# A change to a kernel

A Trainium2 kernel in raw Bass. Each change is traced through the code before it is run; then its result is given, and at the end why.

## The inputs

From the reference program:

~~~python
D_MODEL = 1024
BATCH = 1
SEQ = 512
DEPTH = 2
CHUNK = 64
N_MIXERS = 2
EPS = 1e-6
A_HEADS = 16
A_KV_HEADS = 4
A_GROUP = A_HEADS // A_KV_HEADS
A_HEAD_DIM = 64
A_WINDOW = 128
A_WIN_CHUNKS = A_WINDOW // CHUNK
A_BAND = A_WIN_CHUNKS * CHUNK
A_QKV_DIM = (A_HEADS + 2 * A_KV_HEADS) * A_HEAD_DIM
REL_BUCKETS = 32
REL_MAX_DIST = 128
B_HEADS = 4
B_KEY_DIM = D_MODEL // 2
B_VAL_DIM = D_MODEL
B_HK = B_KEY_DIM // B_HEADS
B_HV = B_VAL_DIM // B_HEADS
B_GATE_RANK = 16
B_GATE_NORM = 16.0
B_IN_DIM = 2 * B_KEY_DIM + 2 * B_VAL_DIM + B_GATE_RANK
D_FF = 2816
CONV_W = 3
N_A_LAYERS = (DEPTH + 1) // 2
N_B_LAYERS = DEPTH // 2
NEG = -1e30
kernel_name = "hybrid_swa_sink_gla_convffn"
_drawn_inputs = setup_inputs
def setup_inputs(seed: int = 0) -> dict:
    key = jax.random.key(seed)
    ks = jax.random.split(key, 20)
    f32 = jnp.float32
    nrm = lambda k, shape, scale: jax.random.normal(k, shape, f32) * scale
    return {
        "x": nrm(ks[0], (BATCH, SEQ, D_MODEL), 1.0),
        "mix_norm": 1.0 + nrm(ks[1], (DEPTH, D_MODEL), 0.05),
        "ffn_norm": 1.0 + nrm(ks[2], (DEPTH, D_MODEL), 0.05),
        "final_norm": 1.0 + nrm(ks[3], (D_MODEL,), 0.05),
        "rel_bias": nrm(ks[4], (REL_BUCKETS, A_HEADS), 0.5),
        "a_w_qkv": nrm(ks[5], (N_A_LAYERS, D_MODEL, A_QKV_DIM), D_MODEL ** -0.5),
        "a_sinks": nrm(ks[6], (N_A_LAYERS, A_HEADS), 0.5),
        "a_w_o": nrm(ks[7], (N_A_LAYERS, A_HEADS * A_HEAD_DIM, D_MODEL), (A_HEADS * A_HEAD_DIM) ** -0.5),
        "b_w_in": nrm(ks[8], (N_B_LAYERS, D_MODEL, B_IN_DIM), D_MODEL ** -0.5),
        "b_w_gate": nrm(ks[9], (N_B_LAYERS, B_GATE_RANK, B_KEY_DIM), B_GATE_RANK ** -0.5),
        "b_gate_bias": nrm(ks[10], (N_B_LAYERS, B_KEY_DIM), 0.1),
        "b_norm": 1.0 + nrm(ks[11], (N_B_LAYERS, B_HV), 0.05),
        "b_w_o": nrm(ks[12], (N_B_LAYERS, B_VAL_DIM, D_MODEL), B_VAL_DIM ** -0.5),
        "f_w_up": nrm(ks[13], (DEPTH, D_MODEL, 2 * D_FF), D_MODEL ** -0.5),
        "f_conv_w": nrm(ks[14], (DEPTH, CONV_W, D_FF), CONV_W ** -0.5),
        "f_conv_b": nrm(ks[15], (DEPTH, D_FF), 0.02),
        "f_w_down": nrm(ks[16], (DEPTH, D_FF, D_MODEL), D_FF ** -0.5),
    }
def setup_inputs(seed=0):
    import zlib
    import numpy as np
    out = dict(_drawn_inputs(seed))
    spreads = {}
    factors = {'a_sinks': 8.0, 'f_conv_b': 3.413}
    for name, (base, spread) in spreads.items():
        noise = np.random.default_rng([zlib.crc32(name.encode()), seed]).standard_normal(out[name].shape)
        drawn = base * np.exp(spread * noise) if base else spread * noise
        out[name] = __import__('jax').numpy.asarray(drawn.astype(out[name].dtype))
    for name, factor in factors.items():
        out[name] = (out[name] * factor).astype(out[name].dtype)
    return out
~~~

## The kernel

This version passes the check below. Parts that the changes do not touch are left out, as marked.

~~~python
from contextlib import ExitStack
import numpy as np
import concourse.bass as bass
from concourse import mybir
F32, F32R, U32 = mybir.dt.float32, mybir.dt.float32r, mybir.dt.uint32
ALU, ACT, AX = mybir.AluOpType, mybir.ActivationFunctionType, mybir.AxisListType
P = 128
T = 512
D = 1024
KT_D = D // P
FF = 2816
FT = FF // P
CHUNK = 64
# ... lines 14 to 20 left out
RANK = 16
# ... lines 22 to 25 left out
TH = T // 2
# ... lines 27 to 32 left out
UP = (UP0, UP1)
F0, PAIRS = (0, 12), (6, 5)
AL_COUNT = (0, 2 * PAIRS[0] + 1)
AL_LAYER = 2 * (PAIRS[0] + PAIRS[1]) + 2
# ... lines 37 to 41 left out
COUNT = {(4 * chunk + n, name): 28 * chunk + i + 1
# ... lines 43 to 48 left out
def trunk(nc, xT, gains, w_qkv, sinks, rel_bias, w_o, w_bin, w_ga, w_gate, b_norm, w_bo, w_up, conv_w, conv_b,
          w_down0, w_down1, onehot, ident, causal, causal_pair, out, bias_rows):
    with ExitStack() as ctx:
        place_at = [-(-nc.sbuf_base // 64) * 64]
        def place(name, shape, dt=F32, at=None):
            size = 4 * int(np.prod(shape[1:]))
            if at is None and dt == F32R:
                place_at[0] += (PHASE - place_at[0]) % ROW
            offset = place_at[0] if at is None else at
            if at is None:
                place_at[0] += -(-size // 64) * 64
            return nc.alloc_sbuf_tensor_at(name, shape, dt, offset=offset)
        def sem(name):
            return ctx.enter_context(nc.semaphore(name))
        place_at[0] += (PHASE - place_at[0]) % ROW
        XH = place("XH", [P, KT_D, T], F32R)
        XL = place("XL", [P, KT_D, T], F32R)
        weights_at = place_at[0]
        KIB = 1024
        WH, WL, WRAW = [], [], []
        for slot, at in enumerate((42, 50, 0, 8)):
            at = weights_at + at * KIB
# ... lines 71 to 73 left out
        DH, DL, DRAW = {}, {}, {}
        for slot, name in enumerate(("Z4", "Z3", "W22", "Z1", "W11", "Z2", "W12")):
            at = weights_at + 6 * slot * KIB
# ... lines 77 to 80 left out
        place_at[0] = weights_at + 58 * KIB
# ... lines 82 to 86 left out
        R = place("R", [P, T])
        STD = place("STD", [P, T])
        SS = place("SS", [P, T])
        Z3RAW = place("Z3RAW", [P, PAIRS[0] * P], at=place_at[0] - 8 * T)
        SQ = place("SQ", [P, 2, T])
        CV = place("CV", [P, 2, T], at=place_at[0] - 8 * T)
# ... lines 93 to 115 left out
        assert place_at[0] <= nc.sbuf_usable_end
        region = ffn_at
        place_at[0] = region
        half = 4 * PAIRS[0] * 7 * TH
        AH = place("AH", [P, PAIRS[0], 7, TH], F32R, at=region)
# ... lines 121 to 129 stand in the diff
        VT = place("VT", [P, 2, T])
        V = place("V", [P, 2, 4, KV * HD])
        QT = place("QT", [P, 2, NCH, 2 * CHUNK])
        SB = place("SB", [P, 2, 4, P])
        PB = place("PB", [P, 2, 4, P])
# ... lines 135 to 146 left out
        place_at[0] = region
# ... lines 148 to 159 left out
        place_at[0] = vtt_at = spare_at
# ... lines 161 to 170 left out
        PS = ctx.enter_context(nc.psum_tensor("PS", [P, 8, T], F32))
        raw_landed = [sem(f"raw_landed{s}") for s in range(SLOTS)]
        hi_ready, lo_ready = sem("hi_ready"), sem("lo_ready")
        unit_done = sem("unit_done")
# ... lines 175 to 184 left out
        bias_ready, k_dup = sem("bias_ready"), sem("k_dup")
        vt_done, v_copied = sem("vt_done"), sem("v_copied")
        scores_done, s_ready, max_ready = sem("scores_done"), sem("s_ready"), sem("max_ready")
        exp_done, p_ready, pt_done, pt_ready = sem("exp_done"), sem("p_ready"), sem("pt_done"), sem("pt_ready")
        pv_done, oh_ready, ol_ready = sem("pv_done"), sem("oh_ready"), sem("ol_ready")
# ... lines 190 to 196 stand in the diff
        c_copied, d_ready, e_ready, epr_ready = sem("c_copied"), sem("d_ready"), sem("e_ready"), sem("epr_ready")
        vtt_done, vv_ready = sem("vtt_done"), sem("vv_ready")
        kd_ready, ku_ready, am_zero = sem("kd_ready"), sem("ku_ready"), sem("am_zero")
        carried = sem("carried")
        a_done, am_ready, kut_done, kut_ready = sem("a_done"), sem("am_ready"), sem("kut_done"), sem("kut_ready")
        u_done, st_ready, o_done, o_ready = sem("u_done"), sem("st_ready"), sem("o_done"), sem("o_ready")
        hsum_ready, hms_done, hstd_ready = sem("hsum_ready"), sem("hms_done"), sem("hstd_ready")
# ... lines 204 to 212 stand in the diff
        last_sq_ready = sem("last_sq_ready")
        diag_ready, r_spread = sem("diag_ready"), sem("r_spread")
        gained, pool_fin = sem("gained"), sem("pool_fin")
        fin_ready, out_written = sem("fin_ready"), sem("out_written")
        block = ctx.enter_context(nc.Block())
        def down_cols(n):
            return PAIRS[n // 4 % 2] * P
# ... lines 220 to 227 stand in the diff
            return FT * (n // 8) + F0[n // 4 % 2] + 2 * PAIRS[n // 4 % 2]
        @block.sync
        def _(sp):
            def load(u, src):
                if u >= SLOTS:
                    sp.wait_ge(unit_done, u - SLOTS + 1)
                sp.dma_start(WRAW[u % SLOTS][:], src).then_inc(raw_landed[u % SLOTS], 16)
            def load_fifth(u, src):
                sp.wait_ge(hi_ready, u - SLOTS + 1)
                sp.dma_start(fifth[u][0][:], src).then_inc(raw_landed[0], 16)
            def load_all(u0, src, first, n):
                with sp.Fori(first, n - SLOTS + 1, SLOTS) as i:
                    for s in range(SLOTS):
                        sp.wait_ge(unit_done, i + (u0 + s - SLOTS + 1))
                        sp.dma_start(WRAW[s][:], src[bass.ds(i + s, 1)].rearrange("a p c -> p (a c)"))\
# ... lines 243 to 273 stand in the diff
                if r < 3:
                    sp.wait_ge(down_done, COUNT[n, "W11"])
# ... lines 276 to 284 stand in the diff
            def load_chunk(n0, src=None, next_unit=0):
                for n in range(n0, n0 + 4):
                    load_round(n, src, next_unit)
                if src is not None:
                    sp.wait_ge(down_done, COUNT[n0 + 3, "Z3"])
                    load(next_unit + 2, src[2])
                    sp.wait_ge(down_done, COUNT[n0 + 3, "W22"])
                    load(next_unit + 3, src[3])
            sp.dma_start(WRAW[0][:, 0:D // 2], w_qkv[0, :, 0:D // 2]).then_inc(first_landed, 16)
            sp.dma_start(X[:, 0:2], xT[:, 0:2]).then_inc(x_landed[0], 16)
            sp.dma_start(WRAW[0][:, D // 2:D], w_qkv[0, :, D // 2:D]).then_inc(raw_landed[0], 16)
            sp.dma_start(X[:, 2:4], xT[:, 2:4]).then_inc(x_landed[1], 16)
            sp.dma_start(X[:, 4:6], xT[:, 4:6]).then_inc(x_landed[2], 16)
            sp.dma_start(X[:, 6:8], xT[:, 6:8]).then_inc(x_landed[3], 16)
# ... lines 299 to 312 left out
            sp.wait_ge(vtt_done, 8)
            sp.wait_ge(kd_ready, 4)
            sp.wait_ge(ku_ready, 4)
# ... lines 316 to 323 left out
            for half, pieces in enumerate((((0, 3), (3, 5)), ((0, 1), (1, 3), (3, 5)))):
                tokens = slice(half * TH, (half + 1) * TH)
                for m0, m1 in pieces:
                    sp.wait_ge(fin_ready, DVE_TILES * half + m1)
                    sp.dma_start(out[:, m0:m1, tokens], X[:, m0:m1, tokens]).then_inc(out_written, 16)
                sp.wait_ge(pool_fin, (KT_D - DVE_TILES) * (half + 1))
                sp.dma_start(out[:, DVE_TILES:, tokens], X[:, DVE_TILES:, tokens]).then_inc(out_written, 16)
                sp.wait_ge(fin_ready, DVE_TILES * (half + 1))
                sp.dma_start(out[:, DVE_TILES - 1, tokens], X[:, DVE_TILES - 1, tokens]).then_inc(out_written, 16)
                stores += len(pieces) + 2
            sp.wait_ge(out_written, 16 * stores)
        @block.tensor
        def _(pe):
# ... lines 337 to 349 left out
            def unit(u, s, hi, lo, bank=None, banks=4, evacuated=None, **kw):
                pe.wait_ge(lo_ready, u + 1)
                if evacuated is not None:
                    pe.wait_ge(*evacuated)
                elif not isinstance(u, int) or u >= 4:
                    pe.wait_ge(unit_evac, u - banks + 1)
                product(s, s if bank is None else bank, hi, lo, range(KT_D), 0, **kw).then_inc(unit_done, 1)
# ... lines 357 to 359 left out
            def after_down(n, s):
                if s == 0:
                    pe.wait_ge(x_taken, COUNT[n, "W12"])
                if s == 1:
                    pe.wait_ge(x_taken, COUNT[n, "Z4"])
            def up_phase(layer, st, chunk):
                u0 = UP[layer] + 2 * F0[chunk]
                for j in range(SLOTS):
                    if chunk == 0:
                        unit(u0 + j, j, XH, XL, part_ready=(xl_ready, KT_D * st))
# ... lines 370 to 385 stand in the diff
                for kb in range(PAIRS[n // 4 % 2]):
                    if ready is not None:
                        pe.wait_ge(al_ready, ready(kb))
                    c = slice(kb * P, (kb + 1) * P)
                    for w, act_part in ((DH[name], AH), (DH[name], AL), (DL[name], AH)):
                        last = mm(PS[:, bank, 0:TH], w[:, c], act_part[:, kb, x],
                                  start=start and kb == 0 and w is DH[name] and act_part is AH,
                                  stop=kb == PAIRS[n // 4 % 2] - 1 and w is DL[name],
                                  skip_group_check=not start)
# ... lines 395 to 401 stand in the diff
            def w11(n, ready=None):
                if n % 4 >= 2:
                    pe.wait_ge(x_taken, COUNT[n - 2, "W22"])
                down_product(n, "W11", SETS[n % 2][0], True, ready)
            def w12(n, ready=None):
                if n % 4 == 1:
                    pe.wait_ge(unit_evac, chunk_end(n) - 2)
                if n % 4 >= 2:
                    pe.wait_ge(x_taken, COUNT[n - 2, "W12"])
                down_product(n, "W12", SETS[n % 2][1], True, ready)
            def z2(n, ready=None):
                pe.wait_ge(x_taken, COUNT[n, "W11"])
                down_product(n, "Z2", SETS[n % 2][0], False, ready)
            def z4(n):
                pe.wait_ge(x_taken, COUNT[n, "Z1"])
                down_product(n, "Z4", SETS[n % 2][2], False)
            def z3(n):
                pe.wait_ge(x_taken, COUNT[n, "Z2"])
                down_product(n, "Z3", SETS[n % 2][0], False)
            def w22(n):
                pe.wait_ge(x_taken, COUNT[n, "Z3"])
                down_product(n, "W22", SETS[n % 2][0], False)
            def down_phase(layer, chunk):
                n = 8 * layer + 4 * chunk
                parts = AL_LAYER * layer + AL_COUNT[chunk]
# ... lines 427 to 471 left out
            def scores(k):
# ... lines 473 to 481 left out
                for j in range(2):
                    for half in range(2):
                        q, keys = QT[:, g % 2, 2 * p + j], KT[:, g, half]
                        c = (2 * j + half) * P
                        first = max(2 * p - 1 + j, 0) * CHUNK
# ... lines 487 to 495 left out
            def values(k):
                g, p = divmod(k, 4)
                pe.wait_ge(pt_ready, k + 1)
                if k >= 1:
                    pe.wait_ge(ol_ready, k)
                for j in range(2):
                    for half in range(2):
                        last = mm(PS[64 * half:64 * half + 64, B7, j * P:(j + 1) * P],
                                  V[:, 1 - j if p else 0, p, g * HD:(g + 1) * HD], PT[:, k % 2, 2 * j + half],
                                  start=True, stop=True)
                last.then_inc(pv_done, 1)
# ... lines 507 to 597 left out
            def head_scores(h):
# ... lines 599 to 604 left out
                for p in range(4):
                    c = slice(p * P, (p + 1) * P)
                    mm(PS[:, B4, c], EN[:, h, c], EP[:, h, c], start=True, stop=True)
                    first, second = slice(p * P, p * P + CHUNK), slice(p * P + CHUNK, (p + 1) * P)
# ... lines 609 to 704 left out
        def _(act):
# ... lines 706 to 717 left out
            def x_hi(st, m):
                A(XH[:, m:m + 1, :], X[:, m:m + 1, :], ACT.Copy, scale=GAIN[:, st, m:m + 1]).then_inc(xh_ready, 1)
# ... lines 720 to 723 left out
            def x_tile(st, m, m_even=None):
                par = m % 2 if m_even is None else m_even
# ... lines 726 to 728 left out
                if st < 4:
                    A(XH[:, tile, :], X[:, tile, :], ACT.Copy, scale=GAIN[:, st, tile]).then_inc(xh_ready, 1)
                A(SQ[:, par:par + 1, :], X[:, tile, :], ACT.Square).then_inc(sq_ready, 1)
# ... lines 732 to 734 left out
            def gate_conv(layer, m, par):
                act.wait_ge(unit_evac, 2 * m + (UP[layer] + 2))
                tile = after_wait(m)
                A(CV[:, par], GS[:, par, 2:T + 2], ACT.Identity, bias=CONVB[:, layer, tile],
                  scale=CONVW[:, layer, tile, 2]).then_inc(c0_ready, 1)
            def gate_silu(layer, m, par):
                act.wait_ge(conv_ready, FT * layer + m + 1)
                A(CV[:, par], CV[:, par], ACT.Silu).then_inc(silu_ready, 1)
            def even_hi(layer, m, kb):
                act.wait_ge(t_ready, FT * layer + m + 1)
                pair = after_wait(kb)
                nc.scalar.copy(AH[:, pair, 0:2].rearrange("p o b t -> p (o b) t"), RW[:, 1:3]).then_inc(ah_ready, 1)
            def odd_hi(layer, m, kb):
                act.wait_ge(t_ready, FT * layer + m + 1)
# ... lines 749 to 766 stand in the diff
                def odd_step(i):
                    unit_hi(4 * i + (u0 + 5), 1, 16 * i + (4 * u0 + 32))
                    gate_conv(layer, 2 * i + (f0 + 1), 1)
                    even_hi(layer, 2 * i + f0, i)
                    gate_silu(layer, 2 * i + (f0 + 1), 1)
                    unit_hi(4 * i + (u0 + 6), 2, 16 * i + (4 * u0 + 32))
                hi_unit(u0 + 3)
                gate_conv(layer, f0, 0)
                gate_silu(layer, f0, 0)
                hi_unit(u0 + 4)
                with act.Fori(0, pairs - 2, 1) as i:
                    odd_step(i)
                    unit_hi(4 * i + (u0 + 7), 3, 16 * i + (4 * u0 + 32))
                    gate_conv(layer, 2 * i + (f0 + 2), 0)
                    odd_hi(layer, 2 * i + (f0 + 1), i)
                    gate_silu(layer, 2 * i + (f0 + 2), 0)
# ... lines 783 to 796 stand in the diff
                gate_silu(layer, f + 1, 1)
                act.wait_ge(gated_ready, FT * layer + f + 2)
                nc.scalar.copy(AH[:, kb, 2:4], RW[:, 3:5]).then_inc(ah_ready, 1)
                act.wait_ge(t_ready, FT * layer + f + 2)
                nc.scalar.copy(AH[:, kb, 4:7], RW[:, 5:8]).then_inc(ah_ready, 1)
            def down_round(n, st, next_unit):
                r = n % 4
                whole = st is not None and r
                if whole:
                    act.wait_ge(x_taken, COUNT[n - 1, "Z4"])
                    x_tile(st, 2 * r - 2)
                weight_hi(n, "Z3")
                if whole:
                    act.wait_ge(x_taken, COUNT[n - 1, "W22"])
# ... lines 811 to 822 left out
            def ffn(layer, st):
                u0, n = UP[layer], 8 * layer
                for j in range(2):
                    act.wait_ge(unit_evac, u0 - 1 + j)
# ... lines 827 to 837 left out
                if layer == 0:
                    act.wait_ge(x_taken, COUNT[7, "W12"])
# ... lines 840 to 885 left out
            for hh in range(2):
                for half in range(2):
                    rows = slice(64 * hh, 64 * hh + 64)
# ... lines 889 to 1038 left out
        def _(dve):
            tt, stt, ts = nc.vector.tensor_tensor, nc.vector.scalar_tensor_tensor, nc.vector.tensor_scalar
# ... lines 1041 to 1045 left out
            def lo(u, s):
                dve.wait_ge(hi_ready, u + 1)
                tt(WL[s][:], WRAW[s][:], WH[s][:].bitcast(F32), ALU.subtract).then_inc(lo_ready, 1)
            def lo_unit(u):
                if u in fifth:
                    raw, high, low = fifth[u]
                    dve.wait_ge(hi_ready, u + 1)
                    tt(low[:], raw[:], high[:].bitcast(F32), ALU.subtract).then_inc(lo_ready, 1)
# ... lines 1054 to 1057 left out
            def x_lo(st, m):
                tile = tile_of(m)
                dve.wait_ge(xh_ready, m + (KT_D * st + 1))
                stt(XL[:, tile, :], X[:, tile, :], GAIN[:, st, tile], XH[:, tile, :].bitcast(F32),
                    ALU.mult, ALU.subtract).then_inc(xl_ready, 1)
            def x_add(u_last, m, bank, n=1):
                tile = tile_of(m)
                dve.wait_ge(unit_done, u_last + 1)
                tt(X[:, tile, :], PS[:, bank:bank + 1], X[:, tile, :], ALU.add).then_inc(unit_evac, n)
            def inverse_rms(st):
                dve.wait_ge(std_ready, st + 1)
                nc.vector.reciprocal(R[:], STD[:]).then_inc(r_ready, 1)
                dve.wait_ge(r_ready, st + 1)
            def evacuate_gate(layer, m, par):
                dve.wait_ge(unit_done, UP[layer] + 2 * m + 1)
                tt(GS[:, par, 2:T + 2], PS[:, 2 * par], R[:], ALU.mult).then_inc(unit_evac, 2)
            def convolve(layer, m, par):
                f = FT * layer + m
                tile = tile_of(m)
                dve.wait_ge(c0_ready, f + 1)
# ... lines 1078 to 1089 stand in the diff
            def even_sums(layer, m):
                gated(layer, m, 0)
                stt(RW[:, 2], RW[:, 1], -1.0, RW[:, 0], ALU.mult, ALU.subtract).then_inc(t_ready, 1)
            def odd_sums(layer, chunk, m, kb):
                gated(layer, m, 1)
                tt(RW[:, 5], RW[:, 3], RW[:, 2], ALU.add).then_inc(nt2_ready, 1)
                tt(RW[:, 6], RW[:, 0], RW[:, 3], ALU.subtract)
                dve.wait_ge(nt2_ready, kb + ((FT * layer + F0[chunk]) // 2 + 1))
                stt(RW[:, 7], RW[:, 5], -1.0, RW[:, 4], ALU.mult, ALU.subtract).then_inc(t_ready, 1)
            def even_lo(layer, chunk, kb):
                dve.wait_ge(ah_ready, 2 * kb + (AL_LAYER * layer + AL_COUNT[chunk] + 1))
                tt(parts(AL, kb, 0, 2), RW[:, 1:3], parts(AH, kb, 0, 2).bitcast(F32), ALU.subtract).then_inc(al_ready, 1)
# ... lines 1102 to 1138 stand in the diff
                if n % 4:
                    dve.wait_ge(down_done, COUNT[n - 1, "Z4"])
                else:
                    dve.wait_ge(unit_done, chunk_end(n) - 1)
                c = slice(0, down_cols(n))
                tt(DRAW["Z4"][:, c], DRAW["Z2"][:, c], DRAW["W12"][:, c], ALU.add).then_inc(summed["Z4"], 1)
            def take(n, name, bank, m, tokens, op, behind=None):
                dve.wait_ge(down_done, COUNT[n, name])
                if behind:
                    dve.wait_ge(x_taken, COUNT[n, behind])
                x = X[:, 2 * (n % 4) + m, tokens]
                tt(x, x, PS[:, SETS[n % 2][bank], 0:TH], op).then_inc(x_taken, 1)
            t1, t2 = slice(TH, T), slice(0, TH)
            def take_w11(n):
                take(n, "W11", 0, 0, t1, ALU.add)
            def take_w12(n):
                take(n, "W12", 1, 0, t1, ALU.add, "W11")
            def take_z1(n):
                take(n, "Z1", 2, 1, t2, ALU.subtract)
            def take_z2(n):
                take(n, "Z2", 0, 0, t2, ALU.subtract)
            def take_z4(n):
                take(n, "Z4", 2, 0, t2, ALU.add, "Z2")
            def take_z3(n):
                take(n, "Z3", 0, 1, t2, ALU.add, "Z1")
            def take_w22(n):
                take(n, "W22", 0, 1, t1, ALU.subtract)
            def up_steps(layer, chunk):
                u0, f0, n, pairs = UP[layer] + 2 * F0[chunk], F0[chunk], 4 * (2 * layer + chunk), PAIRS[chunk]
                def odd_step(i):
                    evacuate_gate(layer, 2 * i + (f0 + 1), 1)
                    lo(4 * i + (u0 + 5), 1)
# ... lines 1171 to 1180 stand in the diff
                    evacuate_gate(layer, 2 * i + (f0 + 2), 0)
                    lo(4 * i + (u0 + 7), 3)
# ... lines 1183 to 1242 stand in the diff
                        weight_lo(m + 1, "Z1")
                        take_z4(m)
                        sum_z4(m + 1)
                        weight_lo(m + 1, "W11")
                    else:
                        weight_lo(m + 1, "W11")
                        take_z4(m)
                        sum_z4(m + 1)
                        weight_lo(m + 1, "Z1")
                m = n + 3
                take_z3(m - 1)
# ... lines 1254 to 1273 stand in the diff
                u0, n = UP[layer], 8 * layer
                for j in range(2):
                    x_add(u0 - 2 + j, 6 + j, 2 + j)
# ... lines 1277 to 1283 stand in the diff
                take_w12(n + 3)
                take_w22(n + 3)
                lo_unit(u0 + 2 * F0[1] + 2)
                up_steps(layer, 1)
                down_rounds(n + 4, None if layer else st + 1, None if layer else B_V)
                if layer == 0:
                    take_w12(n + 7)
                    take_w22(n + 7)
                    x_lo(st + 1, 6)
                    x_lo(st + 1, 7)
                    lo_unit(B_V + 2)
            first = slice(0, D // 2)
            dve.wait_ge(first_hi, 1)
            tt(WL[0][:, first], WRAW[0][:, first], WH[0][:, first].bitcast(F32), ALU.subtract).then_inc(first_lo, 1)
            dve.wait_ge(gain_landed, 16)
            for m in range(KT_D):
# ... lines 1300 to 1302 left out
                if m == 1:
                    rest = slice(D // 2, D)
                    dve.wait_ge(hi_ready, 1)
                    tt(WL[0][:, rest], WRAW[0][:, rest], WH[0][:, rest].bitcast(F32), ALU.subtract).then_inc(lo_ready, 1)
# ... lines 1307 to 1309 left out
            for t in range(2):
                dve.wait_ge(unit_done, A_K + t + 1)
                for half in range(2):
                    rows = slice(64 * half, 64 * half + 64)
# ... lines 1314 to 1317 left out
            for t in range(2):
                dve.wait_ge(unit_done, A_V + t + 1)
                tt(VT[:, t], PS[:, 2 + t], R[:], ALU.mult).then_inc(unit_evac, 1)
                lo_unit(5 + t)
            def queries(u):
                dve.wait_ge(unit_done, u + 1)
# ... lines 1324 to 1388 left out
            for first in (0, LO):
                rows = slice(first, first + RANK)
# ... lines 1391 to 1486 left out
            def last_inverse(half):
# ... lines 1488 to 1490 left out
                for t in (2 * half, 2 * half + 1):
                    ts(STD[:, t * P:(t + 1) * P], IDENT[:], RMS[:, t:t + 1], None, ALU.mult).then_inc(diag_ready, 1)
            def last_scale(half, tiles):
# ... lines 1494 to 1496 left out
                for m in tiles:
                    if m == 1:
                        nc.vector.tensor_copy(R[:, tokens], spread).then_inc(r_ready, 1)
                        dve.wait_ge(r_ready, 5 + half)
                    stt(X[:, m, tokens], X[:, m, tokens], GAIN[:, 4, m:m + 1], R[:, tokens] if m else spread,
                        ALU.mult, ALU.mult).then_inc(fin_ready, 1)
# ... lines 1503 to 1513 left out
        def _(pool):
# ... lines 1515 to 1519 left out
            def sum_square(st, m, par=None):
                par = m % 2 if par is None else par
                pool.wait_ge(sq_ready, m + (KT_D * st + 1))
                if isinstance(m, int) and m == 0:
                    if st:
                        pool.wait_ge(std_ready, st)
                    nc.gpsimd.tensor_copy(SS[:], SQ[:, 0]).then_inc(ss_ready, 1)
                    pool.wait_ge(ss_ready, KT_D * st + 1)
                else:
                    nc.gpsimd.tensor_tensor(SS[:], SS[:], SQ[:, par], ALU.add).then_inc(ss_ready, 1)
                    pool.wait_ge(ss_ready, m + (KT_D * st + 1))
            def ffn(layer, st):
# ... lines 1532 to 1555 stand in the diff
                        sum_square(st + 1, m)
            nc.gpsimd.memset(ONES[:], 1.0).then_inc(ones_set, 1)
            pool.wait_ge(ones_set, 1)
            nc.gpsimd.memset(EPSC[:], EPS).then_inc(eps_set, 1)
# ... lines 1560 to 1581 left out
            pool.wait_ge(down_done, COUNT[7, "W22"])
            nc.gpsimd.memset(GAT[0:32, :], 1.0).then_inc(small_set, 2)
            pool.wait_ge(small_set, 3)
            for h in range(BH):
# ... lines 1586 to 1588 left out
                nc.gpsimd.tensor_tensor(EP[:, h], EP[:, h], R[:], ALU.mult).then_inc(epr_ready, 1)
# ... lines 1590 to 1593 left out
            for h in range(BH):
                pool.wait_ge(unit_evac, B_K + h + 1)
                pool.wait_ge(ln_ready, h + 1)
                nc.gpsimd.tensor_tensor(EU[:, h], EU[:, h], KS[:, h % 2], ALU.mult).then_inc(ku_ready, 1)
# ... lines 1598 to 1643 left out
def kernel(x, mix_norm, ffn_norm, final_norm, rel_bias, a_w_qkv, a_sinks, a_w_o, b_w_in, b_w_gate, b_gate_bias,
# ... lines 1645 to 1657 left out
    def quarters(w, chunk):
        f0, pairs = F0[chunk], PAIRS[chunk]
# ... lines 1660 to 1684 left out
~~~

## The check

Each version is built for the chip and then run in the instruction-level simulator with its race detector on. The run must end, and the outputs must be finite and agree with the reference within bounds. A version can fail by a data race, a semaphore race, a deadlock, NaN or inf, wrong values, a read of memory that it has not written, or a refusal by the build. The simulator fills memory that was never written with NaN and refuses most reads of bytes that still belong to an earlier tile.

## Change 1, to the kernel above

~~~diff
--- before.py
+++ after.py
@@ -121,9 +121,10 @@
         AL = place("AL", [P, PAIRS[0], 7, TH], F32R, at=region + half)
         place_at[0] = region + 2 * half
         RW = place("RW", [P, 8, TH])
-        RAW21 = place("RAW21", [P, PAIRS[0] * P], at=place_at[0] - 32 * TH)
-        RAW22 = place("RAW22", [P, PAIRS[0] * P], at=place_at[0] - 20 * TH)
+        sums_at = place_at[0] - 32 * TH
         GS = place("GS", [P, 2, T + 2])
+        WSUM = [place(f"WSUM{i}", [P, PAIRS[0] * P], at=sums_at + 4 * i * PAIRS[0] * P) for i in range(4)]
+        assert sums_at + 16 * PAIRS[0] * P <= place_at[0]
         end_ffn = place_at[0]
         place_at[0] = region
         KT = place("KT", [P, KV, 2, T])
@@ -190,7 +191,7 @@
         dve_step = sem("dve_step")
         pool_step = sem("pool_step")
         c0_ready, c1_ready, conv_ready = sem("c0_ready"), sem("c1_ready"), sem("conv_ready")
-        silu_ready, slr_ready, ah_ready, al_ready = sem("silu_ready"), sem("slr_ready"), sem("ah_ready"), sem("al_ready")
+        silu_ready, value_ready, ah_ready, al_ready = sem("silu_ready"), sem("value_ready"), sem("ah_ready"), sem("al_ready")
         gal_ready, ga_done, ga_ready = sem("gal_ready"), sem("ga_done"), sem("ga_ready")
         z_done, ln_ready, gk_ready, cum_done = sem("z_done"), sem("ln_ready"), sem("gk_ready"), sem("cum_done")
         act_step = sem("act_step")
@@ -204,9 +205,8 @@
         sg_ready, y_ready, yh_ready, yl_ready = sem("sg_ready"), sem("y_ready"), sem("yh_ready"), sem("yl_ready")
         t_ready, nt2_ready, gated_ready = sem("t_ready"), sem("nt2_ready"), sem("gated_ready")
         plain = {name: sem(f"plain_{name}") for name in ("Z1", "Z3", "W11", "W12", "W22")}
-        raw21_landed, raw22_landed = sem("raw21_landed"), sem("raw22_landed")
         added = {name: sem(f"added_{name}") for name in ("Z1", "Z3")}
-        summed = {name: sem(f"summed_{name}") for name in ("Z1", "Z2", "Z3", "Z4")}
+        summed = {name: sem(f"summed_{name}") for name in ("Z2", "Z4")}
         down_hi = {name: sem(f"down_hi_{name}") for name in PRODUCTS}
         down_lo = {name: sem(f"down_lo_{name}") for name in PRODUCTS}
         down_done, x_taken = sem("down_done"), sem("x_taken")
@@ -220,8 +220,10 @@
         def quarter(n, name):
             layer, chunk, r = n // 8, n // 4 % 2, n % 4
             return (w_down0, w_down1)[chunk][layer, r, ("W11", "W12", "W21", "W22").index(name)]
-        def later(n):
-            return 3 * (n // 4) + n % 4
+        def with_sum(n, name):
+            if n % 4 == 0:
+                return DRAW["Z1"] if name == "Z1" else Z3RAW
+            return WSUM[((3, 1) if name == "Z1" else (0, 2))[n % 2 == 0]]
         def chunk_end(n):
             return UP[n // 8] + 2 * (F0[n // 4 % 2] + 2 * PAIRS[n // 4 % 2])
         def gated_end(n):
@@ -243,31 +245,33 @@
                           .then_inc(raw_landed[s], 16)
             def load_down(n, name):
                 sp.dma_start(DRAW[name][:, 0:down_cols(n)], quarter(n, name)).then_inc(plain[name], 16)
-            def load_21(n):
-                sp.dma_start(RAW21[:, 0:down_cols(n)], quarter(n, "W21")).then_inc(raw21_landed, 16)
-            def load_22(n):
-                sp.dma_start(RAW22[:, 0:down_cols(n)], quarter(n, "W22")).then_inc(raw22_landed, 16)
+            def load_21(n, name):
+                sp.dma_start(with_sum(n, name)[:, 0:down_cols(n)], quarter(n, "W21")).then_inc(plain[name], 16)
             def load_up(layer, chunk):
                 u0, n = UP[layer], 4 * (2 * layer + chunk)
                 first, last = 2 * F0[chunk], 2 * (F0[chunk] + 2 * PAIRS[chunk])
                 load_all(u0, w_up[layer], first + (SLOTS if chunk else 0), last - SLOTS)
-                sp.dma_start(DRAW["Z1"][:, 0:down_cols(n)], quarter(n, "W21")).then_inc(plain["Z1"], 16)
-                sp.dma_start(Z3RAW[:, 0:down_cols(n)], quarter(n, "W21")).then_inc(plain["Z3"], 16)
+                load_21(n, "Z1")
+                load_21(n, "Z3")
                 load_down(n, "W11")
                 load_down(n, "W12")
                 for j in range(last - SLOTS, last):
                     load(u0 + j, w_up[layer, j])
                 sp.wait_ge(unit_done, u0 + last)
                 load_down(n, "W22")
-                sp.wait_ge(t_ready, FT * layer + F0[chunk] + 2 * PAIRS[chunk])
-                load_21(n + 1)
+                sp.wait_ge(conv_ready, FT * layer + F0[chunk] + 2 * PAIRS[chunk])
+                load_21(n + 1, "Z1")
                 sp.wait_ge(al_ready, AL_LAYER * layer + AL_COUNT[chunk] + 2 * PAIRS[chunk] + 1)
-                load_22(n + 1)
+                load_21(n + 1, "Z3")
+                load_21(n + 2, "Z1")
+                load_21(n + 2, "Z3")
             def load_round(n, src, next_unit):
                 r = n % 4
-                if r in (1, 2):
+                if r == 1:
+                    sp.wait_ge(down_lo["Z1"], n + 1)
+                    load_21(n + 2, "Z1")
                     sp.wait_ge(down_lo["Z3"], n + 1)
-                    load_22(n + 1)
+                    load_21(n + 2, "Z3")
                 if r:
                     sp.wait_ge(down_done, COUNT[n - 1, "W22"])
                     load_down(n, "W22")
@@ -276,9 +280,6 @@
                     load_down(n + 1, "W11")
                     sp.wait_ge(down_done, COUNT[n, "W12"])
                     load_down(n + 1, "W12")
-                if r < 2:
-                    sp.wait_ge(summed["Z3"], later(n + 1))
-                    load_21(n + 2)
                 if src is not None and r == 2:
                     load(next_unit, src[0])
                     load(next_unit + 1, src[1])
@@ -370,16 +371,16 @@
                     else:
                         after_down(8 * layer + 3, j)
                         if j == 3:
-                            pe.wait_ge(gated_ready, FT * layer + F0[1])
+                            pe.wait_ge(value_ready, FT * layer + F0[1])
                         unit(u0 + j, j, XH, XL)
                     if chunk == 0 and j == 0:
                         mean_square(st)
                 gated = FT * layer + F0[chunk]
                 with pe.Fori(1, PAIRS[chunk], 1) as i:
                     unit(4 * i + u0, 0, XH, XL)
-                    unit(4 * i + (u0 + 1), 1, XH, XL, evacuated=(gated_ready, 2 * i + (gated - 1)))
+                    unit(4 * i + (u0 + 1), 1, XH, XL, evacuated=(value_ready, 2 * i + (gated - 1)))
                     unit(4 * i + (u0 + 2), 2, XH, XL)
-                    unit(4 * i + (u0 + 3), 3, XH, XL, evacuated=(gated_ready, 2 * i + gated))
+                    unit(4 * i + (u0 + 3), 3, XH, XL, evacuated=(value_ready, 2 * i + gated))
             def down_product(n, name, bank, start, ready=None):
                 pe.wait_ge(down_lo[name], n + 1)
                 x = BLOCK[name]
@@ -395,7 +396,7 @@
                 last.then_inc(down_done, 1)
             def z1(n, ready=None):
                 if n % 4 == 1:
-                    pe.wait_ge(gated_ready, gated_end(n) - 1)
+                    pe.wait_ge(value_ready, gated_end(n) - 1)
                 if n % 4 >= 2:
                     pe.wait_ge(x_taken, COUNT[n - 2, "Z4"])
                 down_product(n, "Z1", SETS[n % 2][2], True, ready)
@@ -749,18 +750,18 @@
                 pair = after_wait(kb)
                 nc.scalar.copy(AH[:, pair, 2:7].rearrange("p o b t -> p (o b) t"), RW[:, 3:8]).then_inc(ah_ready, 1)
             def weight_hi(n, name):
-                if name in ("Z1", "Z3") and n % 4 == 0:
-                    act.wait_ge(added[name], 16 * (n // 4 + 1))
-                elif name in ("Z1", "Z3"):
-                    act.wait_ge(summed[name], later(n))
+                if name in ("Z1", "Z3"):
+                    act.wait_ge(added[name], 16 * (n + 1))
                 elif name in ("Z2", "Z4"):
                     act.wait_ge(summed[name], n + 1)
                 else:
                     act.wait_ge(plain[name], 16 * (n + 1))
-                if name == "Z3":
-                    act.wait_ge(*((unit_done, chunk_end(n)) if n % 4 == 0 else (down_done, COUNT[n - 1, "Z3"])))
+                if name == "Z3" and n % 4 == 0:
+                    act.wait_ge(unit_done, chunk_end(n))
+                elif name == "Z3" or name == "Z1" and n % 4:
+                    act.wait_ge(down_done, COUNT[n - 1, name])
                 c = slice(0, down_cols(n))
-                raw = DRAW[name] if name != "Z3" else RAW22 if n % 4 else Z3RAW
+                raw = with_sum(n, name) if name in ("Z1", "Z3") else DRAW[name]
                 nc.scalar.copy(DH[name][:, c], raw[:, c]).then_inc(down_hi[name], 1)
             def up_steps(layer, chunk):
                 u0, f0, n, pairs = UP[layer] + 2 * F0[chunk], F0[chunk], 4 * (2 * layer + chunk), PAIRS[chunk]
@@ -783,14 +784,14 @@
                     unit_hi(4 * i + (u0 + 8), 0, 16 * i + (4 * u0 + 48))
                 f, kb = f0 + 2 * pairs - 2, pairs - 1
                 odd_step(pairs - 2)
+                weight_hi(n, "Z1")
                 hi_unit(u0 + 4 * pairs - 1)
                 gate_conv(layer, f, 0)
                 odd_hi(layer, f - 1, kb - 1)
                 gate_silu(layer, f, 0)
                 weight_hi(n, "W11")
-                weight_hi(n, "Z1")
+                weight_hi(n, "W12")
                 weight_hi(n, "Z2")
-                weight_hi(n, "W12")
                 gate_conv(layer, f + 1, 1)
                 even_hi(layer, f, kb)
                 weight_hi(n, "Z4")
@@ -1078,12 +1079,17 @@
                 stt(CV[:, par], GS[:, par, 1:T + 1], CONVW[:, layer, tile, 1], CV[:, par], ALU.mult, ALU.add)                    .then_inc(c1_ready, 1)
                 dve.wait_ge(c1_ready, f + 1)
                 stt(CV[:, par], GS[:, par, 0:T], CONVW[:, layer, tile, 0], CV[:, par], ALU.mult, ALU.add)                    .then_inc(conv_ready, 1)
+            def halves(t):
+                return t.rearrange("p (h t) -> p h t", h=2)
+            def values(layer, m, par):
+                dve.wait_ge(unit_done, UP[layer] + 2 * m + 2)
+                tt(RW[:, 3 * par:3 * par + 2], halves(PS[:, 2 * par + 1]), halves(R[:]), ALU.mult)\
+                    .then_inc(value_ready, 1)
             def gated(layer, m, par):
-                u = UP[layer] + 2 * m
-                dve.wait_ge(unit_done, u + 2)
-                dve.wait_ge(slr_ready, FT * layer + m + 1)
-                halves = lambda t: t.rearrange("p (h t) -> p h t", h=2)
-                tt(RW[:, 3 * par:3 * par + 2], halves(PS[:, 2 * par + 1]), halves(CV[:, par]), ALU.mult)                    .then_inc(gated_ready, 1)
+                dve.wait_ge(value_ready, FT * layer + m + 1)
+                dve.wait_ge(silu_ready, FT * layer + m + 1)
+                rows = RW[:, 3 * par:3 * par + 2]
+                tt(rows, rows, halves(CV[:, par]), ALU.mult).then_inc(gated_ready, 1)
                 dve.wait_ge(gated_ready, FT * layer + m + 1)
             def parts(t, kb, b0, b1):
                 return t[:, tile_of(kb), b0:b1].rearrange("p o b t -> p (o b) t")
@@ -1102,37 +1108,22 @@
             def odd_lo(layer, chunk, kb):
                 dve.wait_ge(ah_ready, 2 * kb + (AL_LAYER * layer + AL_COUNT[chunk] + 2))
                 tt(parts(AL, kb, 2, 7), RW[:, 3:8], parts(AH, kb, 2, 7).bitcast(F32), ALU.subtract).then_inc(al_ready, 1)
-            def last_lo(layer, chunk, kb):
-                done = 2 * kb + (AL_LAYER * layer + AL_COUNT[chunk] + 2)
-                dve.wait_ge(ah_ready, done)
-                tt(parts(AL, kb, 2, 4), RW[:, 3:5], parts(AH, kb, 2, 4).bitcast(F32), ALU.subtract).then_inc(al_ready, 1)
-                dve.wait_ge(ah_ready, done + 1)
-                tt(parts(AL, kb, 4, 7), RW[:, 5:8], parts(AH, kb, 4, 7).bitcast(F32), ALU.subtract).then_inc(al_ready, 1)
+            def last_lo(layer, chunk, kb, first, end):
+                dve.wait_ge(ah_ready, 2 * kb + (AL_LAYER * layer + AL_COUNT[chunk] + 2 + (first > 2)))
+                tt(parts(AL, kb, first, end), RW[:, first + 1:end + 1], parts(AH, kb, first, end).bitcast(F32), ALU.subtract)\
+                    .then_inc(al_ready, 1)
             def weight_lo(n, name):
                 dve.wait_ge(down_hi[name], n + 1)
                 c = slice(0, down_cols(n))
-                raw = DRAW[name] if name != "Z3" else RAW22 if n % 4 else Z3RAW
+                raw = with_sum(n, name) if name in ("Z1", "Z3") else DRAW[name]
                 tt(DL[name][:, c], raw[:, c], DH[name][:, c].bitcast(F32), ALU.subtract).then_inc(down_lo[name], 1)
-            def sum_z1(n):
-                dve.wait_ge(raw21_landed, 16 * later(n))
-                dve.wait_ge(raw22_landed, 16 * later(n))
-                dve.wait_ge(down_done, COUNT[n - 1, "Z1"])
-                c = slice(0, down_cols(n))
-                tt(DRAW["Z1"][:, c], RAW21[:, c], RAW22[:, c], ALU.add).then_inc(summed["Z1"], 1)
-            def sum_z3(n):
-                dve.wait_ge(summed["Z1"], later(n))
+            def sum_z2(n):
+                dve.wait_ge(added["Z1"], 16 * (n + 1))
+                if n % 4:
+                    dve.wait_ge(down_done, COUNT[n - 1, "Z2"])
                 dve.wait_ge(plain["W11"], 16 * (n + 1))
                 c = slice(0, down_cols(n))
-                tt(RAW22[:, c], RAW21[:, c], DRAW["W11"][:, c], ALU.add).then_inc(summed["Z3"], 1)
-            def sum_z2(n):
-                if n % 4:
-                    dve.wait_ge(summed["Z1"], later(n))
-                    dve.wait_ge(down_done, COUNT[n - 1, "Z2"])
-                else:
-                    dve.wait_ge(added["Z1"], 16 * (n // 4 + 1))
-                dve.wait_ge(plain["W11"], 16 * (n + 1))
-                c = slice(0, down_cols(n))
-                tt(DRAW["Z2"][:, c], DRAW["Z1"][:, c], DRAW["W11"][:, c], ALU.add).then_inc(summed["Z2"], 1)
+                tt(DRAW["Z2"][:, c], with_sum(n, "Z1")[:, c], DRAW["W11"][:, c], ALU.add).then_inc(summed["Z2"], 1)
             def sum_z4(n):
                 dve.wait_ge(summed["Z2"], n + 1)
                 dve.wait_ge(plain["W12"], 16 * (n + 1))
@@ -1171,10 +1162,16 @@
                     even_sums(layer, 2 * i + f0)
                     convolve(layer, 2 * i + (f0 + 1), 1)
                     even_lo(layer, chunk, i)
+                    values(layer, 2 * i + (f0 + 1), 1)
                     lo(4 * i + (u0 + 6), 2)
+                if n % 8:
+                    dve.wait_ge(down_lo["Z1"], n)
+                    dve.wait_ge(down_lo["Z3"], n)
+                nc.vector.memset(GS[:, :, 0:2], 0.0)
                 evacuate_gate(layer, f0, 0)
                 lo_unit(u0 + 3)
                 convolve(layer, f0, 0)
+                values(layer, f0, 0)
                 lo_unit(u0 + 4)
                 with dve.Fori(0, pairs - 2, 1) as i:
                     odd_step(i)
@@ -1183,60 +1180,54 @@
                     odd_sums(layer, chunk, 2 * i + (f0 + 1), i)
                     convolve(layer, 2 * i + (f0 + 2), 0)
                     odd_lo(layer, chunk, i)
+                    values(layer, 2 * i + (f0 + 2), 0)
                     lo(4 * i + (u0 + 8), 0)
                 f, kb = f0 + 2 * pairs - 2, pairs - 1
                 odd_step(pairs - 2)
+                sum_z2(n)
+                weight_lo(n, "Z1")
                 evacuate_gate(layer, f, 0)
                 lo_unit(u0 + 4 * pairs - 1)
                 odd_sums(layer, chunk, f - 1, kb - 1)
                 convolve(layer, f, 0)
                 odd_lo(layer, chunk, kb - 1)
-                sum_z2(n)
-                weight_lo(n, "Z1")
+                values(layer, f, 0)
                 weight_lo(n, "W11")
                 evacuate_gate(layer, f + 1, 1)
                 even_sums(layer, f)
-                sum_z4(n)
                 convolve(layer, f + 1, 1)
                 even_lo(layer, chunk, kb)
+                sum_z4(n)
                 weight_lo(n, "W12")
+                values(layer, f + 1, 1)
+                odd_sums(layer, chunk, f + 1, kb)
+                last_lo(layer, chunk, kb, 2, 4)
+                take_w11(n)
+                last_lo(layer, chunk, kb, 4, 7)
                 weight_lo(n, "Z2")
-                dve.wait_ge(silu_ready, FT * layer + f + 2)
-                tt(CV[:, 1], CV[:, 1], R[:], ALU.mult).then_inc(slr_ready, 1)
-                odd_sums(layer, chunk, f + 1, kb)
-                last_lo(layer, chunk, kb)
             def down_rounds(n, st, next_unit):
                 take_z1(n)
-                take_w11(n)
                 weight_lo(n, "Z4")
                 weight_lo(n, "Z3")
                 take_w12(n)
-                sum_z1(n + 1)
                 take_z2(n)
-                sum_z3(n + 1)
                 sum_z2(n + 1)
                 weight_lo(n + 1, "Z1")
                 take_z4(n)
+                weight_lo(n, "W22")
+                weight_lo(n + 1, "W11")
                 sum_z4(n + 1)
-                weight_lo(n + 1, "W11")
-                weight_lo(n, "W22")
                 for m in (n + 1, n + 2):
                     take_z3(m - 1)
                     weight_lo(m, "W12")
+                    weight_lo(m, "Z2")
+                    take_z1(m)
+                    weight_lo(m, "Z4")
+                    take_w22(m - 1)
                     weight_lo(m, "Z3")
-                    take_z1(m)
-                    weight_lo(m, "Z2")
-                    take_w22(m - 1)
-                    weight_lo(m, "Z4")
-                    if st is not None:
-                        x_lo(st, 2 * (m - 1 - n))
-                    sum_z1(m + 1)
                     take_w11(m)
-                    if st is not None:
-                        x_lo(st, 2 * (m - 1 - n) + 1)
                     take_w12(m)
                     weight_lo(m, "W22")
-                    sum_z3(m + 1)
                     take_z2(m)
                     sum_z2(m + 1)
                     if m == n + 1:
@@ -1254,20 +1245,27 @@
                 weight_lo(m, "Z2")
                 take_w11(m)
                 weight_lo(m, "Z4")
+                take_w22(m - 1)
                 weight_lo(m, "W12")
-                take_w22(m - 1)
                 weight_lo(m, "Z3")
                 if st is not None:
-                    x_lo(st, 4)
+                    x_lo(st, 0)
                 take_z1(m)
                 if st is not None:
-                    x_lo(st, 5)
+                    x_lo(st, 1)
+                    x_lo(st, 2)
                 take_z2(m)
                 weight_lo(m, "W22")
+                if st is not None:
+                    x_lo(st, 3)
                 take_z4(m)
                 if next_unit is not None:
                     lo_unit(next_unit)
+                if st is not None:
+                    x_lo(st, 4)
                 take_z3(m)
+                if st is not None:
+                    x_lo(st, 5)
                 if next_unit is not None:
                     lo_unit(next_unit + 1)
             def ffn(layer, st):
@@ -1277,7 +1275,6 @@
                     x_lo(st, 6 + j)
                     if j == 0:
                         lo_unit(u0 + 2)
-                nc.vector.memset(GS[:, :, 0:2], 0.0)
                 inverse_rms(st)
                 up_steps(layer, 0)
                 down_rounds(n, None, u0 + 2 * F0[1])
@@ -1532,24 +1529,24 @@
                 for j in range(2):
                     sum_square(st, 6 + j)
                 pool.wait_ge(r_ready, st + 1)
-                def gate(m, j):
-                    pool.wait_ge(silu_ready, m + (FT * layer + 1))
-                    nc.gpsimd.tensor_tensor(CV[:, j], CV[:, j], R[:], ALU.mult).then_inc(slr_ready, 1)
-                    pool.wait_ge(slr_ready, m + (FT * layer + 1))
-                def add_quarter(n, name, onto, src):
-                    pool.wait_ge(plain[name], 16 * (n // 4 + 1))
+                def add_quarter(n, name):
+                    onto, src = with_sum(n, name), "W22" if name == "Z1" else "W11"
+                    pool.wait_ge(plain[name], 16 * (n + 1))
                     pool.dma_start(onto[:, 0:down_cols(n)], quarter(n, src), accum_op=ALU.add)\
                         .then_inc(added[name], 16)
                 for chunk in range(2):
-                    f0, n = F0[chunk], 4 * (2 * layer + chunk)
-                    with pool.Fori(0, 2 * PAIRS[chunk] - 2, 2) as i:
-                        for j in range(2):
-                            gate(i + (f0 + j), j)
-                    add_quarter(n, "Z1", DRAW["Z1"], "W22")
-                    add_quarter(n, "Z3", Z3RAW, "W11")
-                    gate(f0 + 2 * PAIRS[chunk] - 2, 0)
+                    n = 4 * (2 * layer + chunk)
+                    for m in range(n, n + 3):
+                        add_quarter(m, "Z1")
+                        add_quarter(m, "Z3")
                     if chunk:
-                        for m in range(6):
+                        sum_square(st + 1, 0)
+                    add_quarter(n + 3, "Z1")
+                    if chunk:
+                        sum_square(st + 1, 1)
+                    add_quarter(n + 3, "Z3")
+                    if chunk:
+                        for m in range(2, 6):
                             sum_square(st + 1, m)
                 if layer == 0:
                     for m in (6, 7):
~~~

### Trace

1. Hunks in diff order:
   - RAW21 and RAW22 go. Four `WSUM` buffers appear over RW and GS.
   - `slr_ready` becomes `value_ready`. `raw21_landed`, `raw22_landed` and `summed["Z1"]`, `summed["Z3"]` go.
   - `with_sum(n, name)` replaces `later(n)`.
   - SP: `load_21(n, name)` now increments `plain[name]`. `load_up` prefetches rounds n+1 and n+2, and round 1 loads n0+3.
   - PE: `gated_ready` waits become `value_ready` waits.
   - ACT: `weight_hi` waits on `added[name]` at 16*(n+1), and the tail of `up_steps` is reordered.
   - DVE: `values` multiplies PSUM by R, `gated` multiplies by CV, `last_lo` is split, `sum_z1` and `sum_z3` go, and the rounds are reordered. The GS memset moves into `up_steps`, and `x_lo` moves to the last round.
   - Pool: `gate` goes. `add_quarter` runs for all four rounds, mixed with `sum_square`.

2. Layout. RW takes 8*256*4 = 8192 bytes and `sums_at` is its start. GS takes 2*514*4 = 4112 bytes, padded to 4160. Four WSUM of 768*4 = 3072 bytes end at 12288, under 12352, so the assert holds. WSUM0 is RW rows 0-2 and WSUM1 is rows 3-5. WSUM2 is rows 6-7 and GS bytes 0-1023. WSUM3 is GS bytes 1024-4095.

3. Which rounds use which? For n odd, Z1 takes WSUM3 and Z3 takes WSUM0. For n even and nonzero mod 4, Z1 takes WSUM1 and Z3 takes WSUM2. Rounds 1 and 3 share, and round 2 is alone.

4. Are RW and GS free when loaded? WSUM3 is loaded after `conv_ready` reaches 12 for layer 0, chunk 0. All readers of GS (ACT's c0, DVE's two passes) precede that. The other three wait for `al_ready` at 0+0+12+1 = 13. The al writes number 2*6+1 = 13 with the split `last_lo`, and each follows the ACT copy through `ah_ready`. RW is then dead.

5. Round 3's reuse: `sp.wait_ge(down_lo["Z1"], n + 1)` with n=1 waits for 2, so `weight_lo(1, "Z1")` is done. `sum_z2(1)` stands before it on DVE and the ACT copy before that. Z3 likewise waits for its own 2. The bytes are free.

6. Return to chunk 1: `if n % 8:` waits for `down_lo` Z1 and Z3 at 4, then the memset restores the zero columns that WSUM2 and WSUM3 destroyed. `evacuate_gate` follows on the same FIFO engine, and `convolve` waits for ACT's `c0_ready`, which follows its increment. For n=8 the mixer lies between; its placements are left out.

7. RW under `values`: the par 0 write to rows 0-1 comes after `odd_lo`. Its prior readers are `even_hi` and `even_lo` (joined by `ah_ready`) and the DVE sums, covered through `t_ready`, ACT's `odd_hi` and the `ah_ready` wait in `odd_lo`. The par 1 write to rows 3-4 comes after `even_lo`, with the previous `odd_lo` already past. `gated` waits for `value_ready` at m+1, which covers its same-engine read. One tensor input is PSUM and the other SBUF, which is legal. CV par 0 is rewritten only after `evacuate_gate` of tile m+2, and that stands behind `even_sums` of m on DVE.

8. PSUM banks 1 and 3: PE's unit at i=1 waits for `value_ready` at gated+1 for bank 1 and gated+2 for bank 3. These are the tiles that last used those banks.

9. Now the semaphore counts of `plain["Z1"]`. In chunk 0 the increments come from DMAs for n=0, 1 and 2 (load_up), then 3. Pool waits for 16, 32, 48 and 64. Is each DMA complete before the next on that semaphore is issued? From 0 to 1: `sum_z2(0)` waits for `added["Z1"]` at 16, which follows Pool's wait, and DVE does it before the last convolve. SP's `conv_ready` wait therefore orders it.

10. From 1 to 2 on `plain["Z1"]`: SP issues `load_21(n + 1, "Z1")`, waits for `al_ready` at 13, issues `load_21(n + 1, "Z3")`, then `load_21(n + 2, "Z1")`. Does `al_ready` at 13 imply that load 1 landed? DVE up to `last_lo(..., 4, 7)` waits for `added["Z1"]` only at 16. No printed wait on that chain asks for 32. The first DMA is not waited for by SP either. Two DMAs are thus in flight on one semaphore.

11. `plain["Z3"]` is plainer. `load_21(n + 1, "Z3")` and `load_21(n + 2, "Z3")` follow one another with no wait between, only another DMA issue. Pool's `pool.wait_ge(plain[name], 16 * (n + 1))` at n=1 asks for 32. With 16 from n=0, the other 16 can come partly from load 1 and partly from load 2. The Trainium skill's page "DMA: Bandwidth & Descriptors" says that completion is not FIFO per issuing engine, and that such a wait can pass before the earlier transfer has fully landed. It asks for one semaphore per in-flight slot.

12. Consequence: Pool's accumulate DMA into WSUM0 may start while the plain load of WSUM0 still writes, so the same bytes would also be raced. The root is the ambiguous wait.

13. `added["Z1"]` on Pool: accumulates for n=1 and n=2 are guarded only by `plain`. ACT waits for `added` at 32, while the n=2 accumulate can be issued as soon as `plain["Z1"]` reads 48. Two in-flight DMAs share this semaphore too. The removed code used `raw21_landed` and `raw22_landed`, whose next loads waited on `summed["Z3"]` or `down_lo["Z3"]`; those guards went with it.

14. Deadlock question: in chunk 1 Pool runs `sum_square(st + 1, 0)` before `add_quarter(n + 3, "Z1")`. Tile 0's square is issued by ACT in round 1, after `x_taken` of round 0, and needs nothing from round 3. Tile 1 should be similar, but its exact line is left out. No printed cycle appears.

15. `take_w11(n)` now stands before `last_lo(..., 4, 7)`. If PE multiplied a block 4-6 before W11 in round 0, it would hang. The order in `COUNT` and `down_phase` is left out, so this stays open. `x_lo(st, 0..5)` merely moves later behind `xh_ready`, which is harmless.

16. Weighing: the layout, reuse and RW chains close. The shared `plain` and `added` semaphores have no line that closes them, and the ambiguity arises at the first down phase, in rounds 1 and 2, on every schedule in terms of ordering. A detector of waits met by different increments would be expected to stop there first. The remaining doubt is whether it treats DMAs of one queue as ordered, and the unseen PE order.

Verdict before the run: it fails with a semaphore race (chance of passing: 24 in 100).

### Result

The version failed with a semaphore race.

~~~text
SemaphoreRace: SP (I-264) increments semaphore 191:plain_Z1 from 32 to 48 and is not ordered after Pool (I-9505)'s wait for it >= 32, which can be met by SP (I-261) (incremented it to 32) and also by this update: on hardware the wait may pass after either.
~~~

## Trying a fix

Step 10 found it: Pool's `plain_Z1` wait for 32 belongs to round 1, whose load is I-261; I-264 is round 2's load, raising 32 to 48. Steps 11 and 13 give the same slip on `plain["Z3"]` and `added`, mended here too by waiting before each issue.

~~~diff
--- before.py
+++ after.py
@@ -247,4 +247,6 @@
                 sp.dma_start(DRAW[name][:, 0:down_cols(n)], quarter(n, name)).then_inc(plain[name], 16)
             def load_21(n, name):
+                if n:
+                    sp.wait_ge(plain[name], 16 * n)
                 sp.dma_start(with_sum(n, name)[:, 0:down_cols(n)], quarter(n, "W21")).then_inc(plain[name], 16)
             def load_up(layer, chunk):
@@ -1533,4 +1535,6 @@
                     onto, src = with_sum(n, name), "W22" if name == "Z1" else "W11"
                     pool.wait_ge(plain[name], 16 * (n + 1))
+                    if n:
+                        pool.wait_ge(added[name], 16 * n)
                     pool.dma_start(onto[:, 0:down_cols(n)], quarter(n, src), accum_op=ALU.add)\
                         .then_inc(added[name], 16)
~~~

Each load and each accumulate is now issued only after all earlier ones on its semaphore have landed, so every uncounted increment follows the counted ones. Rounds are issued once each in rising order, so 16 * n is exact. The new waits depend only on DMAs already issued and add no cycle. What remains is a hidden second fault: the mixer's use of the old GS bytes after round 7, or the unseen PE order around `take_w11`. Chance of passing: 70 in 100.

The patched version passed the check.

The run confirms that the reported race is gone and that no second fault shows in the simulator; the patched version was not run on a chip. The patch cures the fault. It gives up the overlap of successive `Z1` loads, of successive `Z3` loads and of accumulates of one name. One semaphore per transfer in flight, declared at `plain` and `added`, would be another place. The `added` wait was not tested alone. That rounds are issued once each in rising order rests partly on calls that are left out; the passing run bears it out.

## Why change 1 failed

For a wait for at least a count, an increment that it did not count is safe when ordered after the wait, or after the increments that the wait counted. The message states the fault, and the added waits supply the second order.

Before the change `plain["Z1"]` and `plain["Z3"]` carried one load a chunk. The other raw halves counted on `raw21_landed` and `raw22_landed`, and the later loads of a chunk stood behind `summed["Z3"]` or `down_lo["Z3"]`, hence behind sums that had waited for the earlier landing.

The result on a chip could be wrong: the accumulate could read bytes that the plain load still writes, and the DMA page says that a write landing in between is lost.

The trace in hindsight. The verdict was right. Step 10 decided it: "No printed wait on that chain asks for 32". The same fault on `plain["Z3"]` in step 11 and on `added` in step 13 was not named by the run.

Step 13 is too wide in two places. The next accumulate on `Z1` is not issued "as soon as" `plain["Z1"]` allows: Pool first passes the `plain["Z3"]` wait of the round before. And "whose next loads waited on `summed["Z3"]` or `down_lo["Z3"]`" holds for the loads in `load_round`; the first of each in a chunk waited on `t_ready` and `al_ready`. "Those guards went with it" is false for `down_lo["Z3"]`: that wait still stands in `load_round` at `r == 1`.

Steps 14 and 15 rested on left-out lines. The patched version keeps that order of Pool's sums and of `take_w11` and ends, which settles both doubts about a hang. Step 6 left n=8 to left-out placements; the run found no fault there.

To carry over. When a change puts a further increment on a semaphore that is waited on by count, check that it is ordered after the wait for the earlier count, or after the increments which that wait counted. For DMAs that are to overlap, one semaphore per transfer in flight is another way.
